# Decoder layer: sparse attention, gated linear attention, routed mixture of experts

A Trainium2 kernel in raw Bass, and a series of changes to it. Each change is traced through the code, then its result is given.

The kernel runs one decoder layer over 256 tokens of 1024 features, with one program per engine, and every dependence between engines is a named semaphore that one instruction increments and another engine awaits. SP loads the projection, compression and output weights through six `stage` slots, then streams expert weights through a ring of nine slots, each reloaded, after its first expert piece, only once its `used` count has risen. The tensor engine does the matmuls and transposes in eight PSUM banks, and ScalarE and VectorE evacuate, normalise and gate the results. Buffers are placed by hand, and late ones such as `ot`, `x1t` and `yout` reuse the bytes of earlier ones at `a_at` and `b_at`, so the semaphores must also order reuse. The experts run in a loop whose number of groups, three steps each, is loaded at run time.

## The inputs

The reference program's inputs, by name, type and shape:

~~~text
x: float32 [1, 256, 1024]
positions: int32 [1, 256]
norm1_g: float32 [1, 1024]
w_in: float32 [1, 1024, 2856]
nsa_q_norm_g: float32 [1, 64]
nsa_k_norm_g: float32 [1, 3, 64]
cmp_pos_k: float32 [1, 32, 64]
cmp_w1_k: float32 [1, 2048, 256]
cmp_w2_k: float32 [1, 256, 64]
cmp_pos_v: float32 [1, 32, 64]
cmp_w1_v: float32 [1, 2048, 256]
cmp_w2_v: float32 [1, 256, 64]
gla_w_gate: float32 [1, 16, 256]
gla_b_gate: float32 [1, 256]
gla_norm_g: float32 [1, 128]
w_out: float32 [1, 1024, 1024]
norm2_g: float32 [1, 1024]
w_router: float32 [1, 1024, 32]
b_router: float32 [1, 32]
w_gate_up: float32 [1, 32, 1024, 2048]
b_gate_up: float32 [1, 32, 2048]
w_down: float32 [1, 32, 1024, 1024]
b_down: float32 [1, 32, 1024]
~~~

## The kernel

This version passes the check below. Parts that the changes do not touch are left out, as marked.

~~~python
import math
import numpy as np
import concourse.bass as bass
from concourse import mybir
from contextlib import ExitStack
F32 = mybir.dt.float32
I32 = mybir.dt.int32
ALU = mybir.AluOpType
ACT = mybir.ActivationFunctionType
AX = mybir.AxisListType
P = 128
S, D = 256, 1024
NT = S // P
DK = D // P
DH = 64
HKV, G = 2, 4
HQ = HKV * G
NCMP, CST, CBL = 15, 16, 32
HID = 256
HKO = 32
NCW = HKO + NCMP
GH, DV, CH = 4, 128, 64
RANK = 16
GTAU = 16.0
E, TOPK, FF = 32, 4, 1024
CAP = 64
ROUNDS = S // CAP
EPS = 1e-6
NEG = -1e30
SCALE = DH ** -0.5
THETA, RD = 500000.0, 16
LIMIT, ALPHA = 7.0, 1.702
PROJ = [("w", 1024, 280), ("kv", 512, 512), ("q", 0, 512), ("gqk", 1304, 512), ("gv", 1816, 512), ("gr", 2344, 512)]
GLR_AT = 2328
NP = len(PROJ)
NF = NP + 4
NSLOT = 6
ORDER = (0, 1, 4, 6, 5, 7, 8, 2, 3)
NRING = len(ORDER)
NSTEP = 3
GROUPS = [-(-(E * (r + 1) - 2) // NSTEP) for r in range(ROUNDS)]
SLOTW = 512 * DK
PIECES = 6
UP_PIECES, DN_PIECES = 4, 2
UP_K, DN_K = DK // UP_PIECES, DK // DN_PIECES
PROJ_BANKS = [4, 5, 6, 7, 4, 5, 6, 7, 6, 7, 6, 7]
UNITS = [(0, 0, 0), (1, 0, 0), (0, 1, 0), (0, 1, 1), (1, 1, 0), (1, 1, 1)]
QUARTERS = [(0, 0), (1, 0), (0, 1), (1, 1)]
N_SMALL = 10
N_LATE = 7
N_CONST = 20
FILLER = -3e38
MAGIC = 12582912.0
TWO_PI = (6.28125, 0.0019340515136718750, 2 * math.pi - 6.28125 - 0.0019340515136718750)
PI32 = 3.1415925
RSQRT_SEED = 1597463007.0
def heads_of(u):
    return HQ if UNITS[u][1] == 0 else HQ // 2
def exps_to(u):
    return sum(heads_of(n) for n in range(u + 1))
def decoder_layer(nc, x, positions, norm1_g, w_in, nsa_q_norm_g, nsa_k_norm_g, cmp_pos_k, cmp_w1_k, cmp_w2_k,
# ... lines 62 to 64 left out
    with ctx:
        place = [(nc.sbuf_base + 31) // 32 * 32]
        def at(name, shape, dt, offset):
            return nc.alloc_sbuf_tensor_at(name, shape, dt, offset=offset)
        def sb(name, shape, dt=F32):
            words = int(np.prod(shape[1:]))
            t = at(name, shape, dt, place[0])
            place[0] += (words * 4 + 31) // 32 * 32
            return t
        stage = [sb(f"stage{i}", [P, SLOTW]) for i in range(NSLOT)]
        ident = sb("ident", [P, P])
        ones = sb("ones", [P, P])
        iota_i = sb("iota_i", [P, CAP], I32)
        iota_f = sb("iota_f", [P, CAP])
        posm = sb("posm", [P, NT, ROUNDS * E + 2])
        gates4 = sb("gates4", [P, NT, ROUNDS * E + 2])
        bias_t = sb("bias_t", [P, 2 * FF // P, E])
        rounds_f = sb("rounds_f", [P, 4])
        rounds_i = sb("rounds_i", [P, 1], I32)
        gt2 = sb("gt2", [P, 2 * DK])
        rs_y = sb("rs_y", [P, NT])
        xr = sb("xr", [P, NT, D])
        bdn = sb("bdn", [P, 512])
        gtt = sb("gtt", [P, S])
        spare = [place[0] + 4 * SLOTW * i for i in range(NRING - NSLOT)]
        stage += [at(f"stage{NSLOT + i}", [P, SLOTW], F32, o) for i, o in enumerate(spare)]
        spare_end = place[0] + 4 * SLOTW * len(spare)
        eb = sb("eb", [P, NT, 256])
        en = sb("en", [P, NT, 256])
        es = sb("es", [P, NT, 256])
        loga = sb("loga", [P, NT, 256])
# ... lines 96 to 113 left out
        qdt = sb("qdt", [P, 2, S])
        kdt = sb("kdt", [P, 2, S])
        ats = sb("ats", [P, 2, NT, 2, P])
        b_at = place[0]
        gv = sb("gv", [P, NT, 512])
        gr = sb("gr", [P, NT, 512])
        wrt = sb("wrt", [P, DK, E])
        brt = sb("brt", [P, E])
        stri = sb("stri", [P, P])
        st = sb("st", [P, 720])
        shared = place[0]
        xs = sb("xs", [P, DK, CAP])
        gu = sb("gu", [P, 2, 512])
        glu = sb("glu", [P, 4, 2, CAP])
        lin = sb("lin", [P, 4, 2, CAP])
        sig = sb("sig", [P, 4, 2, CAP])
        actf = sb("actf", [P, 4, 2, CAP])
        ys = sb("ys", [P, 512])
        onehot = sb("onehot", [P, NT, CAP])
# ... lines 133 to 172 left out
        sgr = at("sgr", [P, NT, 512], F32, shared)
        ot = at("ot", [P, DK, S], F32, a_at)
        gsq = at("gsq", [P, 2, 512], F32, shared + 4096)
        x1t = at("x1t", [P, DK, S], F32, b_at)
        sqx = gsq
        go = at("go", [P, NT, 512], F32, b_at)
        yout = at("yout", [P, NT, D], F32, a_at)
        qd, kd, kstate = eb, en, es
        banks = [ctx.enter_context(nc.psum_tensor(f"bank{i}", [P, 512], F32)) for i in range(8)]
        up_banks, down_bank, x_bank = banks[4:6], banks[6], banks[7]
        st_used = [0]
        def stc(*shape):
            n = int(np.prod(shape))
# ... lines 186 to 204 left out
        s = {n: ctx.enter_context(nc.semaphore("s_" + n)) for n in (
            "xin0 xin1 grows1 grows g1_full g1t xt_full xt ms_x rsx proj_full proj small const act dve rope sin "
            "late rows_full gains glrw glrt_full glrt bias_full bias z_full absz e1 loga b_full bexp dec qd qdt_full qdt at_full ats "
            "u_full sta sgr grg o_full gsq glaout kx_full kx post_full post tb h_full sigh hid ht_full hidt "
            "kc_full kcn kct_full kct gsg rn qt_full qt qr_ready qr_full qrt "
            "sc_full soft nmax pexp scaled pt_full pts pv_full cs_full csub cexp pc pct_full pct oc_half "
            "ot ot_late goT_full ot_gla wo_full x1 sqy sd x1t_full x1t rt_full msk ntop gexp gate gates4 pos_full cnt_full "
            "rounds gt_full gtt yout yout_act out "
            "stage0 stage1 stage2 stage3 stage4 stage5 stage6 stage7 stage8 "
            "used0 used1 used2 used3 used4 used5 used6 used7 used8 xfill xs_first xs oh gu_hi gu_lo up_t glu_in lin_in clamp lin_mul sigm "
            "actf onehot pgr pgw slots pgt ys comb tail0 tail1 tail2 tail3 ").split()}
        def split_k(w):
            return w.rearrange("(k p) n -> p k n", p=P)
        def front_slot(i):
            width = 280 + RANK if i == 0 else 512
            return stage[i % NSLOT][:, 0:DK * width].rearrange("p (k n) -> p k n", k=DK)
        def comp_slot(i):
            return stage[i % NSLOT][:, 0:16 * HID].rearrange("p (k n) -> p k n", k=16)
        def front_arrived(eng, i):
            eng.wait_ge(s[f"stage{i % NSLOT}"], 16 * (i // NSLOT + 1))
        def front_loads(i):
            return len(range(i, NF, NSLOT)) if i < NSLOT else 0
        def slot_of(c):
            return ORDER[c % NRING]
        def rounds_of(c, g):
            return c // NRING + 1 if g is None else g * 2 + (c // NRING + 1)
        def arrived(eng, c, g=None):
            i = slot_of(c)
            n = 16 * (front_loads(i) + c // NRING + 1)
            eng.wait_ge(s[f"stage{i}"], n if g is None else g * 32 + n)
        def consumed(eng, c, g=None):
            eng.wait_ge(s[f"used{slot_of(c)}"], rounds_of(c, g))
        def body_piece(r, j):
            return UP_PIECES + PIECES * r + j
        def piece_of(i, j):
            if j < UP_PIECES:
                return stage[i][:, 0:UP_K * 2 * FF].rearrange("p (k n) -> p k n", k=UP_K)
            return stage[i][:, 0:DN_K * D].rearrange("p (k n) -> p k n", k=DN_K)
        def bc(ap, n):
            return ap.unsqueeze(len(ap.shape)).to_broadcast(list(ap.shape) + [n])
        w_up_v = w_gate_up[0].rearrange("e (j p i) n -> p e j (i n)", p=P, i=UP_K)
        w_dn_v = w_down[0].rearrange("e (j p i) n -> p e j (i n)", p=P, i=DN_K)
        def place_for(i):
            return stage[i][:, 0:SLOTW]
        def features(ti, k):
            j, i = k // UP_K, k % UP_K
            return xr[:, ti, UP_K * P * j:UP_K * P * (j + 1)].rearrange("p (q i) -> p i q", i=UP_K)[:, i, :]
        def expert_source(e, j):
            if j < UP_PIECES:
                return w_up_v[:, e, j, :]
            return w_dn_v[:, e, j - UP_PIECES, :]
        def front_used(eng, i):
            if i < NP:
                eng.wait_ge(s["proj_full"], NT * (i + 1))
            elif i < NP + 2:
                eng.wait_ge(s["h_full"], i - NP + 1)
            else:
                eng.wait_ge(s["wo_full"], i - NP + 1)
        block = ctx.enter_context(nc.Block())
        @block.sync
        def _(sp):
            for ti in range(NT):
                sp.dma_start(xr[:, ti, :], x[0, ti * P:(ti + 1) * P, :]).then_inc(s[f"xin{ti}"], 16)
            w_in_v = split_k(w_in[0])
            for i in range(NF):
# ... lines 270 to 277 left out
                else:
                    m = i - NP - 2
                    src, dst = split_k(w_out[0])[:, :, 512 * m:512 * (m + 1)], front_slot(i)
                sp.dma_start(dst, src).then_inc(s[f"stage{i % NSLOT}"], 16)
                if i == 0:
                    sp.dma_start(front_slot(0)[:, :, 280:280 + RANK], w_in_v[:, :, GLR_AT:GLR_AT + RANK])\
                        .then_inc(s["glrw"], 16)
            for c in range(NRING):
                i = slot_of(c)
                if i < NSLOT:
                    front_used(sp, i + NSLOT * (front_loads(i) - 1))
                elif i == NSLOT:
                    sp.wait_ge(s["u_full"], 1)
                elif i == NSLOT + 1:
                    sp.wait_ge(s["o_full"], 1)
                else:
                    sp.wait_ge(s["oc_half"], 2)
                e, j = (0, c) if c < UP_PIECES else (1, c - UP_PIECES)
                if j >= UP_PIECES:
                    e -= 1
                sp.dma_start(place_for(i), expert_source(e, j)).then_inc(s[f"stage{i}"], 16)
            sp.wait_ge(s["rounds"], 1)
            groups = sp.value_load(rounds_i[0:1, 0:1], min_val=GROUPS[0], max_val=GROUPS[-1])
            def fetch(c, g, expert):
                j = (c - UP_PIECES) % PIECES
                i = slot_of(c)
                sp.wait_ge(s[f"used{i}"], g * 2 + c // NRING)
                sp.dma_start(place_for(i), expert_source(expert, j)).then_inc(s[f"stage{i}"], 16)
            with sp.Fori(0, groups) as g:
                experts = [sp.snap((g * NSTEP + d) % E, min_val=0, max_val=E - 1) for d in range(NSTEP + 2)]
                for c in range(NRING, NRING + NSTEP * PIECES):
                    r, j = (c - UP_PIECES) // PIECES, (c - UP_PIECES) % PIECES
                    fetch(c, g, experts[r + 1 if j < UP_PIECES else r])
            before = sp.snap((groups * NSTEP) % E, min_val=0, max_val=E - 1)
            this = sp.snap((groups * NSTEP + 1) % E, min_val=0, max_val=E - 1)
            fetch(body_piece(0, PIECES - 1), groups, before)
            for j in range(DN_PIECES):
                c = body_piece(0, PIECES) + j
                i = slot_of(c)
                sp.wait_ge(s[f"used{i}"], groups * 2 + c // NRING)
                for half in range(2):
                    part = slice(SLOTW // 2 * half, SLOTW // 2 * (half + 1))
                    sp.dma_start(place_for(i)[:, part], expert_source(this, UP_PIECES + j)[:, part])\
                        .then_inc(s[f"tail{2 * j + half}"], 16)
            for ti in range(NT):
                sp.wait_ge(s["yout"], ti + 1)
                sp.wait_ge(s["yout_act"], ti + 1)
                sp.dma_start(out[0, ti * P:(ti + 1) * P, :], yout[:, ti, :]).then_inc(s["out"], 16)
            sp.wait_ge(s["out"], 16 * NT)
        @block.gpsimd
        def _(pool):
            c = [0]
            def step(ins):
                c[0] += 1
                ins.then_inc(s["const"], 1)
                pool.wait_ge(s["const"], c[0])
            def select(t, compare_op, fill, base, pattern, mult):
                step(nc.gpsimd.affine_select(out=t, in_=t, compare_op=compare_op, fill=fill, base=base,
                                             pattern=pattern, channel_multiplier=mult))
            pool.dma_start(grows2[:], norm2_g[0].rearrange("(j q) -> j q", j=UP_PIECES)).then_inc(s["grows"], 16)
            step(nc.gpsimd.memset(ident[:], 0.0))
            select(ident[:], ALU.not_equal, 1.0, 0, [[-1, P]], 1)
# ... lines 340 to 383 left out
        def _(act):
            n_act = [0]
            def link(ins):
                n_act[0] += 1
                ins.then_inc(s["act"], 1)
                act.wait_ge(s["act"], n_act[0])
# ... lines 390 to 392 left out
                def scaled(dst, src):
                    return nc.scalar.activation(dst, src, ACT.Copy, scale=rs_x[:, ti:ti + 1])
# ... lines 395 to 419 left out
            def evac_pt(u):
                if u:
                    act.wait_ge(s["pv_full"], u)
                for h in range(HKV):
                    act.wait_ge(s["pt_full"], HKV * u + h + 1)
                    nc.scalar.copy(pt[:, h, :], banks[2 + h][:]).then_inc(s["pts"], 1)
# ... lines 426 to 482 left out
            act.wait_ge(s["qr_full"], 3)
            nc.scalar.copy(kst[:], banks[4][:].rearrange("p (b t) -> p b t", b=2)).then_inc(s["qrt"], 1)
            exps(0)
            act.wait_ge(s["ht_full"], 1)
            nc.scalar.copy(hidt[:], banks[5][:, 0:2 * (CH + NCW)].rearrange("p (k n) -> p k n", k=2)).then_inc(s["hidt"], 1)
            exps(1)
            evac_pt(0)
# ... lines 490 to 492 left out
            nc.scalar.copy(kct[0:DH, :], banks[5][0:DH, 384:384 + NCMP])
            nc.scalar.copy(kct[DH:P, :], banks[5][0:DH, 384 + HKO:384 + NCW]).then_inc(s["kct"], 1)
            evac(8)
            for n, t in enumerate((qdt, kdt)):
                act.wait_ge(s["qdt_full"], n + 1)
                nc.scalar.copy(t[:], banks[2 + n][:].rearrange("p (h t) -> p h t", h=2)).then_inc(s["qdt"], 1)
            exps(3)
            evac_pt(2)
# ... lines 501 to 514 left out
            evac_pt(5)
            act.wait_ge(s["pv_full"], 6)
            for ti in range(NT):
                act.wait_ge(s["pct_full"], ti + 1)
                nc.scalar.copy(pt[0:DH, ti, :], banks[2 + ti][0:DH, :]).then_inc(s["pct"], 1)
            act.wait_ge(s["oc_half"], 2)
            for half in range(2):
                nc.scalar.copy(ot[:, 2 * half:2 * half + 2, 0:P],
                               banks[4][:, S * half:S * (half + 1)].rearrange("p (k t) -> p k t", k=2)).then_inc(s["ot"], 1)
            for par in range(2):
                act.wait_ge(s["o_full"], 1)
                nc.scalar.activation(gsq[:, par, :], banks[6 + par][:], ACT.Square).then_inc(s["gsq"], 1)
            for ti in range(NT):
                act.wait_ge(s["goT_full"], ti + 1)
                nc.scalar.copy(ot[:, 4:DK, ti * P:(ti + 1) * P], banks[4 + ti][:].rearrange("p (k t) -> p k t", k=4))\
                    .then_inc(s["ot_gla"], 1)
            def square(q):
                m, ti = QUARTERS[q]
                act.wait_ge(s["x1"], q + 1)
                if q == 0:
                    act.wait_ge(s["glaout"], 1)
                nc.scalar.activation(sqx[:, m, :], xr[:, ti, 512 * m:512 * (m + 1)], ACT.Square,
                                     accum_out=ms2[:, ti, m:m + 1]).then_inc(s["sqy"], 1)
            def root(ti):
                act.wait_ge(s["sd"], 2 * ti + 1)
                nc.scalar.activation(sd_y[:, ti:ti + 1], ms2[:, ti, 1:2], ACT.Sqrt, scale=1.0 / D,
                                     bias=half_y[:, ti:ti + 1]).then_inc(s["sd"], 1)
            def x1t_evac(q):
                m, ti = QUARTERS[q]
                act.wait_ge(s["x1t_full"], q + 1)
                nc.scalar.copy(x1t[:, 4 * m:4 * m + 4, ti * P:(ti + 1) * P],
                               banks[4 + q][:].rearrange("p (k t) -> p k t", k=4)).then_inc(s["x1t"], 1)
            square(0)
            x1t_evac(0)
            square(1)
            act.wait_ge(s["sqy"], 2)
            root(0)
            act.wait_ge(s["sqy"], 1)
            x1t_evac(1)
            square(2)
            x1t_evac(2)
            act.wait_ge(s["sqy"], 2)
            square(3)
            act.wait_ge(s["sqy"], 4)
            root(1)
            x1t_evac(3)
            act.wait_ge(s["ntop"], 1)
            nc.scalar.activation(gate, lgr, ACT.Exp).then_inc(s["gexp"], 1)
            def glu_out(c, g=None):
                consumed(act, c, g)
                nc.scalar.copy(gu[:, 0, :].rearrange("p (i q) -> p q i", i=DN_K),
                               up_banks[0][:].rearrange("p (q i) -> p q i", i=DN_K)).then_inc(s["gu_hi"], 1)
            def down_out(c, g=None):
                consumed(act, c, g)
                nc.scalar.copy(ys[:], down_bank[:]).then_inc(s["ys"], 1)
            def slots_out(n):
                act.wait_ge(s["slots"], n + 1)
                nc.scalar.copy(pgt[:], x_bank[:, 0:S]).then_inc(s["pgt"], 1)
            def gate_of(n):
                act.wait_ge(s["clamp"], 2 * n + 1)
                nc.scalar.activation(sig[:], glu[:], ACT.Sigmoid, scale=ALPHA).then_inc(s["sigm"], 1)
# ... lines 576 to 599 left out
        def _(dve):
            n_dve = [0]
            V = nc.vector
            def link(ins):
                n_dve[0] += 1
                ins.then_inc(s["dve"], 1)
                dve.wait_ge(s["dve"], n_dve[0])
            def newton(a, r, w):
                link(V.tensor_tensor(w, r, r, ALU.mult))
                link(V.scalar_tensor_tensor(out=w, in0=w, scalar=-0.5, in1=a, op0=ALU.mult, op1=ALU.mult))
                return V.scalar_tensor_tensor(out=r, in0=w, scalar=1.5, in1=r, op0=ALU.add, op1=ALU.mult)
            def rsqrt(a, r, w):
                link(V.tensor_scalar(r.bitcast(I32), a.bitcast(I32), 1, None, ALU.arith_shift_right))
                link(V.tensor_scalar(r.bitcast(I32), r.bitcast(I32), -1.0, RSQRT_SEED, ALU.mult, ALU.add))
                link(newton(a, r, w))
                link(newton(a, r, w))
                return newton(a, r, w)
            def place_of(tensor, it, *shape):
                v = tensor[:, :, bass.ds(it, 1)]
                if len(shape) == 1:
                    return v.to_broadcast([P, NT, CAP])
                return v.unsqueeze(3).to_broadcast([P, NT, 2, CAP])
            def slots_of(n):
                if n == 1:
                    return iota_f[:].unsqueeze(1).to_broadcast([P, NT, CAP])
                return iota_f[:].unsqueeze(1).unsqueeze(1).to_broadcast([P, NT, 2, CAP])
            def one_hot(it):
                V.tensor_tensor(onehot[:], slots_of(1), place_of(posm, it, 1), ALU.is_equal).then_inc(s["oh"], 1)
                dve.wait_ge(s["oh"], it + 1)
                V.tensor_tensor(onehot[:], onehot[:], bc(rs_y[:], CAP), ALU.mult).then_inc(s["onehot"], 1)
            def rows_in(n, first=False):
                dve.wait_ge(s["xfill"], n + 1)
                x_rows = x_bank[:].rearrange("p (k n) -> p k n", k=DK)
                if first:
                    V.tensor_tensor(xs[:, 0:4, :], x_rows[:, 0:4, :], bc(gt2[:, DK:DK + 4], CAP), ALU.mult)\
                        .then_inc(s["xs_first"], 1)
                    V.tensor_tensor(xs[:, 4:DK, :], x_rows[:, 4:DK, :], bc(gt2[:, DK + 4:2 * DK], CAP), ALU.mult)\
                        .then_inc(s["xs"], 1)
                else:
                    V.tensor_tensor(xs[:], x_rows, bc(gt2[:, DK:2 * DK], CAP), ALU.mult).then_inc(s["xs"], 1)
# ... lines 640 to 738 left out
            def soft(u):
                br, ti, half = UNITS[u]
                keys = P * (ti + 1)
                per = 512 // keys
                dve.wait_ge(s["sc_full"], u + 1)
                mask = cmask[:, 2 * P - keys:2 * P] if ti == 0 else cmask[:]
                if u > 1:
                    dve.wait_ge(s["pt_full"], HKV * (u - 1))
                for h in range(HKV):
                    V.tensor_tensor(pb[:, u % 2, h, :].rearrange("p (g k) -> p g k", g=per),
                                    banks[h][:].rearrange("p (g k) -> p g k", g=per),
                                    mask.unsqueeze(1).to_broadcast([P, per, keys]), ALU.add).then_inc(s["soft"], 1)
                dve.wait_ge(s["soft"], HKV * (u + 1))
                link(V.reduce_max(smax[:, u, 0:heads_of(u)], pb[:, u % 2].rearrange("p h (g k) -> p (h g) k", g=per), AX.X))
                V.tensor_scalar(smax[:, u, 0:heads_of(u)], smax[:, u, 0:heads_of(u)], -SCALE, None, ALU.mult)\
                    .then_inc(s["nmax"], 1)
            def weigh(u):
                br, ti, half = UNITS[u]
                per = heads_of(u) // HKV
                dve.wait_ge(s["pexp"], exps_to(u))
                co = scoef[:, u, 0:heads_of(u)]
                link(V.reciprocal(co, sden[:, u, 0:heads_of(u)]))
                link(V.tensor_tensor(co.rearrange("p (h g) -> p h g", h=HKV), co.rearrange("p (h g) -> p h g", h=HKV),
                                     gates[:, ti, :, 1 + br].rearrange("p (h g) -> p h g", h=HKV)
                                     [:, :, per * half:per * (half + 1)], ALU.mult))
                v = pb[:, u % 2].rearrange("p h (g k) -> p (h g) k", g=per)
                V.tensor_tensor(v, v, bc(co, 512 // per), ALU.mult).then_inc(s["scaled"], 1)
# ... lines 766 to 783 left out
            link(V.tensor_scalar(ms_k[0:NCW, :], ms_k[0:NCW, :], 1.0 / DH, EPS, ALU.mult, ALU.add))
            link(rsqrt(ms_k[0:NCW, :], rs_k[0:NCW, :], nw_k[0:NCW, :]))
            V.scalar_tensor_tensor(out=kcn[:], in0=kcn[:], scalar=rs_k[0:NCW, :], in1=gk0[:],
                                   op0=ALU.mult, op1=ALU.mult).then_inc(s["kcn"], 1)
            weigh(1)
            soft(2)
            weigh(2)
            soft(3)
            weigh(3)
            soft(4)
            for par in range(2):
                dve.wait_ge(s["at_full"], 1)
                V.tensor_tensor(ats[:, par].rearrange("p t h n -> p (t h) n"),
                                banks[2 + par][:].rearrange("p (a n) -> p a n", a=4),
                                tri[:].unsqueeze(1).to_broadcast([P, 4, P]), ALU.mult).then_inc(s["ats"], 1)
            weigh(4)
            soft(5)
            dve.wait_ge(s["u_full"], 1)
            dve.wait_ge(s["dec"], 1)
            for ci in range(3):
                u = banks[2 + ci % 2][:, (ci // 2) * 256:(ci // 2) * 256 + 256].rearrange("p (h d) -> p h d", h=2)
                if ci == 0:
                    last = V.tensor_copy(sta[:, :, 0, :], u)
# ... lines 807 to 845 left out
            last.then_inc(s["pc"], 1)
            dve.wait_ge(s["sgr"], 1)
            link(V.scalar_tensor_tensor(out=gr[:], in0=sgr[:], scalar=1.0, in1=gr[:], op0=ALU.add, op1=ALU.mult))
            gr4 = gr[:].rearrange("p t (h d) -> p (t h) d", h=GH)
            V.tensor_tensor(gr4, gr4, glag[:].unsqueeze(1).to_broadcast([P, NT * GH, DV]), ALU.mult).then_inc(s["grg"], 1)
            dve.wait_ge(s["oc_half"], 2)
            V.tensor_copy(ot[:, 0:4, P:S], banks[5][:].rearrange("p (k t) -> p k t", k=4)).then_inc(s["ot_late"], 1)
            msv = ms_g.rearrange("p t (h r) -> p t h r", r=2)
            for par in range(2):
                dve.wait_ge(s["gsq"], par + 1)
                last = V.tensor_reduce(msv[:, :, :, par], gsq[:, par, :].rearrange("p (t h d) -> p t h d", t=2, h=2),
                                       AX.X, ALU.add)
            link(last)
# ... lines 859 to 870 left out
            def residual(q):
                m, ti = QUARTERS[q]
                dve.wait_ge(s["wo_full"], q + 1)
                cols = slice(512 * m, 512 * (m + 1))
                V.tensor_tensor(xr[:, ti, cols], banks[2 * ti + m][:], xr[:, ti, cols], ALU.add).then_inc(s["x1"], 1)
            def half_square(ti):
                dve.wait_ge(s["sqy"], 2 * ti + 1)
                V.tensor_scalar(half_y[:, ti:ti + 1], ms2[:, ti, 0:1], 1.0 / D, EPS, ALU.mult, ALU.add).then_inc(s["sd"], 1)
            def root(ti):
                c = slice(ti, ti + 1)
                dve.wait_ge(s["sqy"], 2 * ti + 2)
                dve.wait_ge(s["sd"], 2 * ti + 1)
                link(V.scalar_tensor_tensor(out=ms_y[:, c], in0=ms2[:, ti, 1:2], scalar=1.0 / D, in1=half_y[:, c],
                                            op0=ALU.mult, op1=ALU.add))
                dve.wait_ge(s["sd"], 2 * ti + 2)
                link(V.reciprocal(rs_y[:, c], sd_y[:, c]))
                link(newton(ms_y[:, c], rs_y[:, c], nw_y[:, c]))
            def choose(ti):
                dve.wait_ge(s["rt_full"], ti + 1)
                link(V.scalar_tensor_tensor(out=lg[:, ti, 0:E], in0=banks[4 + ti][:, 0:E],
                                            scalar=rs_y[:, ti:ti + 1], in1=brt[:], op0=ALU.mult, op1=ALU.add))
# ... lines 892 to 933 left out
            for r in range(ROUNDS):
                last = V.tensor_copy(gates4[:, :, r * E:(r + 1) * E], gate)
            last.then_inc(s["gates4"], 1)
            dve.wait_ge(s["gates4"], 1)
            def lin_out(c, g=None):
                consumed(dve, c, g)
                V.tensor_copy(gu[:, 1, :].rearrange("p (i q) -> p q i", i=DN_K),
                              up_banks[1][:].rearrange("p (q i) -> p q i", i=DN_K)).then_inc(s["gu_lo"], 1)
            def swiglu(n, behind=False):
                bias = bias_t[:].rearrange("p (a b c) e -> p a c b e", a=2, b=2)[:, :, :, :, bass.ds(n % E, 1)]
                for a, dst, told in ((0, glu, "glu_in"), (1, lin, "lin_in")):
                    dve.wait_ge(s["up_t"], n * 2 + (a + 1))
                    V.tensor_tensor(dst[:], up_banks[a][:].rearrange("p (c b n) -> p c b n", c=4, b=2),
                                    bias[:, a].to_broadcast([P, 4, 2, CAP]), ALU.add).then_inc(s[told], 1)
                dve.wait_ge(s["glu_in"], n + 1)
                V.tensor_scalar(glu[:], glu[:], LIMIT, None, ALU.min).then_inc(s["clamp"], 1)
                dve.wait_ge(s["lin_in"], n + 1)
                V.tensor_scalar(lin[:], lin[:], LIMIT, -LIMIT, ALU.min, ALU.max).then_inc(s["clamp"], 1)
                dve.wait_ge(s["clamp"], n * 2 + 2)
                V.scalar_tensor_tensor(out=lin[:], in0=lin[:], scalar=1.0, in1=glu[:], op0=ALU.add, op1=ALU.mult)\
                    .then_inc(s["lin_mul"], 1)
                dve.wait_ge(s["lin_mul"], n + 1)
                dve.wait_ge(s["sigm"], n + 1)
                if behind:
                    consumed(dve, body_piece(0, PIECES - 1), groups)
                V.tensor_tensor(actf[:], lin[:], sig[:], ALU.mult).then_inc(s["actf"], 1)
            def slot_gates(n):
                V.tensor_tensor(pgr[:], slots_of(2), place_of(posm, n, 1, 1), ALU.is_equal).then_inc(s["pgr"], 1)
                dve.wait_ge(s["pgr"], n + 1)
                V.tensor_tensor(pgw[:], pgr[:], place_of(gates4, n, 1, 1), ALU.mult).then_inc(s["pgw"], 1)
            lin_out(UP_PIECES - 1)
            rows_in(1)
            one_hot(2)
            slot_gates(0)
            swiglu(0)
            dve.wait_ge(s["rounds"], 1)
            groups = dve.value_load(rounds_i[0:1, 0:1], min_val=GROUPS[0], max_val=GROUPS[-1])
            with dve.Fori(0, groups) as g:
                for r in range(NSTEP):
                    it = dve.snap(g * NSTEP + (r + 1), min_val=1, max_val=ROUNDS * E - 2)
                    lin_out(body_piece(r, UP_PIECES - 1), g)
                    rows_in(it + 1)
                    one_hot(it + 2)
                    dve.wait_ge(s["slots"], it)
                    slot_gates(it)
                    swiglu(it)
            last_step = dve.snap(groups * NSTEP + 1, min_val=E - 1, max_val=ROUNDS * E - 1)
            lin_out(body_piece(0, UP_PIECES - 1), groups)
            dve.wait_ge(s["slots"], last_step)
            slot_gates(last_step)
            swiglu(last_step, behind=True)
            for ti in range(NT):
                dve.wait_ge(s["comb"], last_step * NT + (ti + 1))
                V.tensor_copy(yout[:, ti, 512:D], banks[2 * ti + 1][:]).then_inc(s["yout"], 1)
        @block.tensor
        def _(pe):
            mm, tp = nc.tensor.matmul, nc.tensor.transpose
            pe.wait_ge(s["const"], 2)
            for ti in range(NT):
                pe.wait_ge(s[f"xin{ti}"], 16)
                for half in range(2):
                    for k in range(4):
                        c = 4 * half + k
                        last = tp(banks[2 * ti + half][:, k * P:(k + 1) * P], xr[:, ti, c * P:(c + 1) * P], ident[:])
                    last.then_inc(s["xt_full"], 1)
                if ti == 0:
                    pe.wait_ge(s["grows1"], 16)
                    tp(banks[4][:, 0:DK], grows[:], ident[0:DK, 0:DK]).then_inc(s["g1_full"], 1)
            pe.wait_ge(s["xt"], 4)
            def project(n, part=None):
                name, c0, width = PROJ[n // NT]
                piece, ti = n // NT, n % NT
                width += RANK * (name == "w")
                if part != 1:
                    front_arrived(pe, piece)
                    if piece == 0:
                        pe.wait_ge(s["glrw"], 16)
                    if n in (0, 1):
                        pe.wait_ge(s["g1t"], 1)
                    elif n in (4, 5):
                        pe.wait_ge(s["proj"], n - 3)
                    elif n in (6, 7):
                        pe.wait_ge(s["proj"], n - 3)
                    elif n in (8, 9):
                        pe.wait_ge(s["qd"], n - 7)
                    elif n in (10, 11):
                        pe.wait_ge(s["proj"], n - 3)
                for k in range(DK) if part is None else range(4 * part, 4 * part + 4):
                    last = mm(banks[PROJ_BANKS[n]][:, 0:width], xt[:, k, ti * P:(ti + 1) * P],
                              front_slot(piece)[:, k, 0:width], start=k == 0, stop=k == DK - 1)
                if part != 0:
                    last.then_inc(s["proj_full"], 1)
            def pair(ti, g):
                return rr[:, ti, HKV * g:HKV * (g + 1), :]
            def heads_turned(ti, b, told):
                for g in range(G):
                    last = tp(b[:, g * P:(g + 1) * P], pair(ti, g), ident[:])
                last.then_inc(s[told], 1)
            def hidden(first, end):
                for k in range(first, end):
                    for c in range(2):
                        last = mm(banks[3][CH * c:CH * c + NCW, 0:HID], tb[:, c, k, :],
                                  comp_slot(NP + c)[:, k, :], start=k == 0, stop=k == 15)
                return last
            def scores(u):
# ... lines 1039 to 1041 left out
                if u:
                    pe.wait_ge(s["soft"], HKV * u)
                for n in range(per):
                    g = per * half + n
# ... lines 1046 to 1078 left out
            for ti in range(NT):
                last = tp(banks[0][0:RANK, ti * P:(ti + 1) * P], gt[:, ti, 24:24 + RANK], ident[:])
            last.then_inc(s["glrt_full"], 1)
            project(3)
            pe.wait_ge(s["small"], 16 * N_SMALL)
            pe.wait_ge(s["const"], 4)
            mm(banks[3][:, 0:4 * DH + DV + E], ones[0:1, :], vecs[:], start=True, stop=True)
            pe.wait_ge(s["grows"], 16)
            for i in range(UP_K):
                last = tp(banks[3][:, 448 + UP_PIECES * i:448 + UP_PIECES * (i + 1)],
                          grows2.rearrange("j (q i) -> j i q", i=UP_K)[:, i, :], ident[0:UP_PIECES, 0:UP_PIECES])
            last.then_inc(s["rows_full"], 1)
            for k in range(2 * FF // P):
                rows = brow[:].rearrange("e (a q i) -> e a i q", q=P, i=DN_K)[:, k // DN_K, k % DN_K, :]
                last = tp(banks[1][:, k * E:(k + 1) * E], rows, ident[0:E, 0:E])
            last.then_inc(s["bias_full"], 1)
            pe.wait_ge(s["glrt"], 1)
            for ti in range(NT):
# ... lines 1097 to 1217 left out
            turned(4)
            pe.wait_ge(s["soft"], HKV * 6)
            for ti in range(NT):
                for g in range(G):
# ... lines 1222 to 1229 left out
            for ti in range(NT):
                for hp in range(2):
                    for par in range(2):
                        h = 2 * hp + par
                        c0 = (2 * ti + hp) * DV
                        mm(banks[6 + par][:, c0:c0 + DV], ats[:, par, ti, hp, :], gv[:, ti, h * DV:(h + 1) * DV],
                           start=ti == 0 and hp == 0, stop=True, skip_group_check=True)
            def state_part(hp):
                for ti in range(NT):
                    c0 = (2 * ti + hp) * DV
                    for j in range(2):
                        ci = 2 * ti + j
                        if ci:
                            for par in range(2):
                                last = mm(banks[6 + par][64 * j:64 * j + 64, c0:c0 + DV],
                                          qdt[par * 64:par * 64 + 64, hp, ti * P + 64 * j:ti * P + 64 * j + 64],
                                          sta[par * 64:par * 64 + 64, hp, ci - 1, :], start=False, stop=True,
                                          skip_group_check=True)
                return last
            values(5)
            pe.wait_ge(s["pc"], 1)
            for ti in range(NT):
                for g in range(G):
                    last = tp(banks[2 + ti][0:DH, g * P:(g + 1) * P], pcs[:, ti, g, :], ident[:])
                last.then_inc(s["pct_full"], 1)
            state_part(0)
            state_part(1).then_inc(s["o_full"], 1)
            pe.wait_ge(s["pct"], 2)
            for swap in range(2):
                for a in range(2):
                    for ti in range(NT):
                        h = ti ^ swap
                        last = mm(banks[4 + ti][a * DH:(a + 1) * DH, h * 256:(h + 1) * 256],
                                  vcs[h * HKO:h * HKO + NCMP, :],
                                  pt[h * HKO:h * HKO + NCMP, ti, :].rearrange("p (g a q) -> p a g q", a=2, q=P)[:, a],
                                  start=False, stop=True, skip_group_check=True)
                last.then_inc(s["oc_half"], 1)
                pe.wait_ge(s["oc_half"], swap + 1)
            def project_out(q, first, end):
                m, ti = QUARTERS[q]
                i = NP + 2 + m
                front_arrived(pe, i)
                for k in range(first, end):
                    last = mm(banks[2 * ti + m][:], ot[:, k, ti * P:(ti + 1) * P], front_slot(i)[:, k, :],
                              start=k == 0, stop=k == DK - 1)
                if end == DK:
                    last.then_inc(s["wo_full"], 1)
            pe.wait_ge(s["ot"], 1)
            project_out(0, 0, 2)
            pe.wait_ge(s["ot"], 2)
            project_out(0, 2, 4)
            project_out(1, 0, 4)
            pe.wait_ge(s["ot_late"], 1)
            project_out(2, 0, 4)
            project_out(3, 0, 4)
            for ti in range(NT):
                pe.wait_ge(s["glaout"], ti + 1)
                for k in range(4):
                    last = tp(banks[4 + ti][:, k * P:(k + 1) * P], go[:, ti, k * P:(k + 1) * P], ident[:])
                last.then_inc(s["goT_full"], 1)
            def rows_turned(q):
                m, ti = QUARTERS[q]
                pe.wait_ge(s["x1"], q + 1)
                for c in range(4):
                    last = tp(banks[4 + q][:, c * P:(c + 1) * P], features(ti, 4 * m + c), ident[:])
                last.then_inc(s["x1t_full"], 1)
            def route(ti):
                pe.wait_ge(s["x1t"], 2 * ti + 2)
                for k in range(DK):
                    last = mm(banks[4 + ti][:, 0:E], x1t[:, k, ti * P:(ti + 1) * P], wrt[:, k, :],
                              start=k == 0, stop=k == DK - 1)
                last.then_inc(s["rt_full"], 1)
            def gated_bias():
                for r in range(4):
                    mm(banks[r][:], gtt[r * E:(r + 1) * E, (r // 2) * P:(r // 2 + 1) * P], bdn[r * E:(r + 1) * E, :],
                       start=False, stop=True, skip_group_check=True)
            def keep_rows(ti):
                for m in range(2):
                    mm(banks[2 * ti + m][:], ident[:], xr[:, ti, 512 * m:512 * (m + 1)], start=True, stop=True)
            pe.wait_ge(s["ot_gla"], 1)
            project_out(0, 4, DK)
            pe.wait_ge(s["ot_gla"], 2)
            project_out(1, 4, DK)
            rows_turned(0)
# ... lines 1314 to 1319 left out
            route(1)
            pe.wait_ge(s["x1"], 4)
            keep_rows(0)
            pe.wait_ge(s["msk"], 2)
# ... lines 1324 to 1353 left out
            def slots(n):
                pe.wait_ge(s["pgw"], n + 1)
                for ti in range(NT):
                    last = tp(x_bank[:, ti * P:(ti + 1) * P], pgw[:, ti].rearrange("p a n -> p (a n)"), ident[:])
                last.then_inc(s["slots"], 1)
            def turn(n):
                for a, told in ((0, "gu_hi"), (1, "gu_lo")):
                    pe.wait_ge(s[told], n + 1)
                    for c in range(4):
                        last = tp(up_banks[a][:, c * P:(c + 1) * P], gu[:, a, c * P:(c + 1) * P], ident[:])
                    last.then_inc(s["up_t"], 1)
# ... lines 1365 to 1401 left out
            def down(r, g, it):
                pe.wait_ge(s["actf"], it)
                for j in range(DN_PIECES):
                    c = body_piece(r, UP_PIECES + j)
                    arrived(pe, c, g)
                    down_rows(j, slot_of(c), 0, DN_K).then_inc(s[f"used{slot_of(c)}"], 1)
# ... lines 1408 to 1433 left out
def kernel(x, positions, norm1_g, w_in, nsa_q_norm_g, nsa_k_norm_g, cmp_pos_k, cmp_w1_k, cmp_w2_k,
# ... lines 1435 to 1448 left out
    aps = [nc.dram_tensor(n, a.shape, mybir.dt.from_np(a.dtype), kind="ExternalInput").ap() for n, a in arrays.items()]
    y = nc.dram_tensor("y", (1, S, D), F32, kind="ExternalOutput").ap()
# ... lines 1451 to 1454 left out
~~~

## The check

Each version is built for the chip and then run in the instruction-level simulator with its race detector on. The run must end, and the outputs must be finite and agree with the reference within bounds. A version can fail by a data race (a PSUM bank conflict among them), a semaphore race, a deadlock, NaN or inf, wrong values, a read of memory that it has not written, or a refusal by the build. The simulator fills memory that was never written with NaN and refuses most reads of bytes that still belong to an earlier tile.

## Change 1, to the kernel above

~~~diff
--- before.py
+++ after.py
@@ -787,8 +787,8 @@
                                    op0=ALU.mult, op1=ALU.mult).then_inc(s["kcn"], 1)
             weigh(1)
             soft(2)
+            soft(3)
             weigh(2)
-            soft(3)
             weigh(3)
             soft(4)
             for par in range(2):
@@ -796,8 +796,8 @@
                 V.tensor_tensor(ats[:, par].rearrange("p t h n -> p (t h) n"),
                                 banks[2 + par][:].rearrange("p (a n) -> p a n", a=4),
                                 tri[:].unsqueeze(1).to_broadcast([P, 4, P]), ALU.mult).then_inc(s["ats"], 1)
+            soft(5)
             weigh(4)
-            soft(5)
             dve.wait_ge(s["u_full"], 1)
             dve.wait_ge(s["dec"], 1)
             for ci in range(3):
@@ -849,7 +849,7 @@
             gr4 = gr[:].rearrange("p t (h d) -> p (t h) d", h=GH)
             V.tensor_tensor(gr4, gr4, glag[:].unsqueeze(1).to_broadcast([P, NT * GH, DV]), ALU.mult).then_inc(s["grg"], 1)
             dve.wait_ge(s["oc_half"], 2)
-            V.tensor_copy(ot[:, 0:4, P:S], banks[5][:].rearrange("p (k t) -> p k t", k=4)).then_inc(s["ot_late"], 1)
+            V.tensor_copy(ot[:, 0:4, P:S], banks[5][:].rearrange("p (k t) -> p k t", k=4)).then_inc(s["ot"], 1)
             msv = ms_g.rearrange("p t (h r) -> p t h r", r=2)
             for par in range(2):
                 dve.wait_ge(s["gsq"], par + 1)
~~~

The change moves `soft(3)` before `weigh(2)` and `soft(5)` before `weigh(4)`, and makes the Vector copy into `ot[:, 0:4, P:S]` increment `ot` instead of `ot_late`. Two things are to be checked: whether `sc_full` and `pt_full` reach the counts the moved `soft` calls await without needing the later `weigh`, and whether each tensor-block wait on `ot` and `ot_late` is met by the writes it guards.

`soft(3)` waits for `sc_full` at 4 and, by `HKV * (u - 1)`, for `pt_full` at 4; `soft(5)` waits for 6 and 8. `evac_pt` counts two of `pt_full` per unit, so 4 covers units 0 and 1, and 8 covers units 0 to 3. `scores(3)` and `scores(5)` wait for `soft` at 6 and 10, which earlier `soft` calls supply. The moved calls write `pb[:, 1]`, while `weigh(2)` and `weigh(4)` work on `pb[:, 0]`. These counts themselves ask nothing of the later `weigh`; the order in which the tensor block calls `scores` and `turned` lies in lines left out.

`ot` now takes three increments: two from ScalarE's copies into columns `0:P`, one from VectorE's copy into `P:S`. All start from `oc_half` at 2, on two engines that nothing orders there. `pe.wait_ge(s["ot"], 1)` guards `project_out(0, 0, 2)`, which reads `ot[:, 0:2, 0:P]`. VectorE can supply that 1 while ScalarE has written nothing, so the wait is a semaphore race.

As a second fault, `pe.wait_ge(s["ot_late"], 1)` has lost the increment it counted, but the tensor queue meets the wait on `ot` first.

Verdict: it fails with a semaphore race.

Result: the version failed with a semaphore race.

~~~text
SemaphoreRace: PE (I-2083) waits for semaphore $181 s_ot >= 1, which can be met by DVE (I-1140) (incremented it to 1) and also by Activation (I-620) (incremented it to 2), Activation (I-621) (incremented it to 3): on hardware the wait may pass after either.
~~~

## Change 2, to the kernel above

~~~diff
--- before.py
+++ after.py
@@ -1274,14 +1274,9 @@
                               start=k == 0, stop=k == DK - 1)
                 if end == DK:
                     last.then_inc(s["wo_full"], 1)
-            pe.wait_ge(s["ot"], 1)
-            project_out(0, 0, 2)
             pe.wait_ge(s["ot"], 2)
-            project_out(0, 2, 4)
-            project_out(1, 0, 4)
-            pe.wait_ge(s["ot_late"], 1)
-            project_out(2, 0, 4)
-            project_out(3, 0, 4)
+            for q in range(4):
+                project_out(q, 0, 4)
             for ti in range(NT):
                 pe.wait_ge(s["glaout"], ti + 1)
                 for k in range(4):
~~~

The change replaces the staged waits on `ot` and `ot_late` with one wait for `ot` at 2, followed by `project_out(q, 0, 4)` for all four quarters. Two things are to be checked: whether each bank's sum opens once at `k == 0` and is continued by its later `project_out` call, and whether `ot[:, 0:4, P:S]` is written before quarters 2 and 3 read it.

`QUARTERS` sends the four sums to `banks[2 * ti + m]`, which is banks 0, 1, 2 and 3 in turn. Each `project_out(q, 0, 4)` sets `start` only at `k == 0`, and the printed later calls `project_out(0, 4, DK)` and `project_out(1, 4, DK)` begin at `k` 4 without it. Each sum has a bank to itself, so one start clears no other sum. The new loop leaves the opening of the sums as it was.

`pe.wait_ge(s["ot"], 2)` counts ScalarE's two copies, which write `ot[:, 0:2, 0:P]` and `ot[:, 2:4, 0:P]`. Quarters 0 and 1 have `ti` 0 and read those columns. Quarters 2 and 3 have `ti` 1 and read `ot[:, k, 128:256]`, which VectorE's copy into `ot[:, 0:4, P:S]` writes; its increment goes to `ot_late`.

After its `oc_half` waits and before the first matmul of quarter 2 into `banks[2]`, the tensor block waits only for `ot` at 2 and, through `front_arrived`, `stage2` and `stage3` at 32. VectorE's copy stands behind the `sgr` wait and two multiplies of `gr`, and ScalarE does not wait for it. The matmul can read `ot` before the copy writes it, a data race on `ot`.

Verdict: it fails with a data race.

Result: the version failed with a data race.

~~~text
RaceCondition: Single-core race (core 0)
READ(ot_141) without proper synchronization with prior op WRITE(ot_141) which is DVE instruction #202, but this READ is only synchronized with DVE instructions through #199.
Prior Instruction I-1140 : DVE TensorCopy wait:S[s_oc_half]>=2 out=[dt.float32@ot_141_set+128:[[2048, 128], [256, 4], [1, 128]]] in=[dt.float32@bank5_set:[[512, 128], [1, 512]]]  update:S[s_ot_late]++1
Current Instruction I-2094 :  PE Matmult wait:S[s_stage2]>=32 out=[dt.float32@bank2_set:[[512, 128], [1, 512]]] in=[dt.float32@stage2_51_set:[[4096, 128], [1, 512]], dt.float32@ot_141_set+128:[[2048, 128], [1, 128]]] start_tensor_calc=True stop_tensor_calc=False tile_size=(128, 128) tile_position=(0, 0) 
~~~

## Change 3, to the kernel above

This one passes the check and is taken as given; later changes start from it.

~~~diff
--- before.py
+++ after.py
@@ -35,12 +35,14 @@
 NP = len(PROJ)
 NF = NP + 4
 NSLOT = 6
-ORDER = (0, 1, 4, 6, 5, 7, 8, 2, 3)
+ORDER = (0, 1, 4, 6, 5, 7, 8, 2, 3, 9)
 NRING = len(ORDER)
-NSTEP = 3
+NSTEP = 5
 GROUPS = [-(-(E * (r + 1) - 2) // NSTEP) for r in range(ROUNDS)]
+NPOS = NSTEP * GROUPS[-1] + 3
 SLOTW = 512 * DK
 PIECES = 6
+USES = NSTEP * PIECES // NRING
 UP_PIECES, DN_PIECES = 4, 2
 UP_K, DN_K = DK // UP_PIECES, DK // DN_PIECES
 PROJ_BANKS = [4, 5, 6, 7, 4, 5, 6, 7, 6, 7, 6, 7]
@@ -76,8 +78,8 @@
         ones = sb("ones", [P, P])
         iota_i = sb("iota_i", [P, CAP], I32)
         iota_f = sb("iota_f", [P, CAP])
-        posm = sb("posm", [P, NT, ROUNDS * E + 2])
-        gates4 = sb("gates4", [P, NT, ROUNDS * E + 2])
+        posm = sb("posm", [P, NT, NPOS])
+        gates4 = sb("gates4", [P, NT, NPOS])
         bias_t = sb("bias_t", [P, 2 * FF // P, E])
         rounds_f = sb("rounds_f", [P, 4])
         rounds_i = sb("rounds_i", [P, 1], I32)
@@ -86,7 +88,7 @@
         xr = sb("xr", [P, NT, D])
         bdn = sb("bdn", [P, 512])
         gtt = sb("gtt", [P, S])
-        spare = [place[0] + 4 * SLOTW * i for i in range(NRING - NSLOT)]
+        spare = [place[0] + 4 * SLOTW * i for i in range(NRING - NSLOT - 1)]
         stage += [at(f"stage{NSLOT + i}", [P, SLOTW], F32, o) for i, o in enumerate(spare)]
         spare_end = place[0] + 4 * SLOTW * len(spare)
         eb = sb("eb", [P, NT, 256])
@@ -117,12 +119,15 @@
         b_at = place[0]
         gv = sb("gv", [P, NT, 512])
         gr = sb("gr", [P, NT, 512])
+        stage.append(at(f"stage{NRING - 1}", [P, SLOTW], F32, a_at))
+        assert place[0] == a_at + 4 * SLOTW
         wrt = sb("wrt", [P, DK, E])
         brt = sb("brt", [P, E])
         stri = sb("stri", [P, P])
         st = sb("st", [P, 720])
         shared = place[0]
         xs = sb("xs", [P, DK, CAP])
+        yout_at = place[0]
         gu = sb("gu", [P, 2, 512])
         glu = sb("glu", [P, 4, 2, CAP])
         lin = sb("lin", [P, 4, 2, CAP])
@@ -176,7 +181,7 @@
         x1t = at("x1t", [P, DK, S], F32, b_at)
         sqx = gsq
         go = at("go", [P, NT, 512], F32, b_at)
-        yout = at("yout", [P, NT, D], F32, a_at)
+        yout = at("yout", [P, NT, D], F32, yout_at)
         qd, kd, kstate = eb, en, es
         banks = [ctx.enter_context(nc.psum_tensor(f"bank{i}", [P, 512], F32)) for i in range(8)]
         up_banks, down_bank, x_bank = banks[4:6], banks[6], banks[7]
@@ -210,8 +215,8 @@
             "sc_full soft nmax pexp scaled pt_full pts pv_full cs_full csub cexp pc pct_full pct oc_half "
             "ot ot_late goT_full ot_gla wo_full x1 sqy sd x1t_full x1t rt_full msk ntop gexp gate gates4 pos_full cnt_full "
             "rounds gt_full gtt yout yout_act out "
-            "stage0 stage1 stage2 stage3 stage4 stage5 stage6 stage7 stage8 "
-            "used0 used1 used2 used3 used4 used5 used6 used7 used8 xfill xs_first xs oh gu_hi gu_lo up_t glu_in lin_in clamp lin_mul sigm "
+            "stage0 stage1 stage2 stage3 stage4 stage5 stage6 stage7 stage8 stage9 "
+            "used0 used1 used2 used3 used4 used5 used6 used7 used8 used9 xfill xs_first xs oh gu_hi gu_lo up_t glu_in lin_in clamp lin_mul sigm "
             "actf onehot pgr pgw slots pgt ys comb tail0 tail1 tail2 tail3 ").split()}
         def split_k(w):
             return w.rearrange("(k p) n -> p k n", p=P)
@@ -227,11 +232,11 @@
         def slot_of(c):
             return ORDER[c % NRING]
         def rounds_of(c, g):
-            return c // NRING + 1 if g is None else g * 2 + (c // NRING + 1)
+            return c // NRING + 1 if g is None else g * USES + (c // NRING + 1)
         def arrived(eng, c, g=None):
             i = slot_of(c)
             n = 16 * (front_loads(i) + c // NRING + 1)
-            eng.wait_ge(s[f"stage{i}"], n if g is None else g * 32 + n)
+            eng.wait_ge(s[f"stage{i}"], n if g is None else g * (16 * USES) + n)
         def consumed(eng, c, g=None):
             eng.wait_ge(s[f"used{slot_of(c)}"], rounds_of(c, g))
         def body_piece(r, j):
@@ -290,8 +295,10 @@
                     sp.wait_ge(s["u_full"], 1)
                 elif i == NSLOT + 1:
                     sp.wait_ge(s["o_full"], 1)
+                elif i == NSLOT + 2:
+                    sp.wait_ge(s["oc_half"], 2)
                 else:
-                    sp.wait_ge(s["oc_half"], 2)
+                    sp.wait_ge(s["rt_full"], NT)
                 e, j = (0, c) if c < UP_PIECES else (1, c - UP_PIECES)
                 if j >= UP_PIECES:
                     e -= 1
@@ -301,20 +308,18 @@
             def fetch(c, g, expert):
                 j = (c - UP_PIECES) % PIECES
                 i = slot_of(c)
-                sp.wait_ge(s[f"used{i}"], g * 2 + c // NRING)
+                sp.wait_ge(s[f"used{i}"], g * USES + c // NRING)
                 sp.dma_start(place_for(i), expert_source(expert, j)).then_inc(s[f"stage{i}"], 16)
             with sp.Fori(0, groups) as g:
                 experts = [sp.snap((g * NSTEP + d) % E, min_val=0, max_val=E - 1) for d in range(NSTEP + 2)]
                 for c in range(NRING, NRING + NSTEP * PIECES):
                     r, j = (c - UP_PIECES) // PIECES, (c - UP_PIECES) % PIECES
                     fetch(c, g, experts[r + 1 if j < UP_PIECES else r])
-            before = sp.snap((groups * NSTEP) % E, min_val=0, max_val=E - 1)
             this = sp.snap((groups * NSTEP + 1) % E, min_val=0, max_val=E - 1)
-            fetch(body_piece(0, PIECES - 1), groups, before)
             for j in range(DN_PIECES):
                 c = body_piece(0, PIECES) + j
                 i = slot_of(c)
-                sp.wait_ge(s[f"used{i}"], groups * 2 + c // NRING)
+                sp.wait_ge(s[f"used{i}"], groups * USES + c // NRING)
                 for half in range(2):
                     part = slice(SLOTW // 2 * half, SLOTW // 2 * (half + 1))
                     sp.dma_start(place_for(i)[:, part], expert_source(this, UP_PIECES + j)[:, part])\
@@ -970,14 +975,14 @@
             groups = dve.value_load(rounds_i[0:1, 0:1], min_val=GROUPS[0], max_val=GROUPS[-1])
             with dve.Fori(0, groups) as g:
                 for r in range(NSTEP):
-                    it = dve.snap(g * NSTEP + (r + 1), min_val=1, max_val=ROUNDS * E - 2)
+                    it = dve.snap(g * NSTEP + (r + 1), min_val=1, max_val=NSTEP * GROUPS[-1])
                     lin_out(body_piece(r, UP_PIECES - 1), g)
                     rows_in(it + 1)
                     one_hot(it + 2)
                     dve.wait_ge(s["slots"], it)
                     slot_gates(it)
                     swiglu(it)
-            last_step = dve.snap(groups * NSTEP + 1, min_val=E - 1, max_val=ROUNDS * E - 1)
+            last_step = dve.snap(groups * NSTEP + 1, min_val=E - 1, max_val=NSTEP * GROUPS[-1] + 1)
             lin_out(body_piece(0, UP_PIECES - 1), groups)
             dve.wait_ge(s["slots"], last_step)
             slot_gates(last_step)
~~~

## Change 4, on top of change 3

~~~diff
--- before.py
+++ after.py
@@ -308,7 +308,7 @@
             def fetch(c, g, expert):
                 j = (c - UP_PIECES) % PIECES
                 i = slot_of(c)
-                sp.wait_ge(s[f"used{i}"], g * USES + c // NRING)
+                sp.wait_ge(s[f"used{i}"], g * 2 + c // NRING)
                 sp.dma_start(place_for(i), expert_source(expert, j)).then_inc(s[f"stage{i}"], 16)
             with sp.Fori(0, groups) as g:
                 experts = [sp.snap((g * NSTEP + d) % E, min_val=0, max_val=E - 1) for d in range(NSTEP + 2)]
~~~

The change makes the wait in `fetch` count `g * 2` uses of a slot per group in place of `g * USES`. Two things are to be checked: whether that count implies, in every group, that the slot's previous piece has been consumed before the load overwrites it, and whether the loads counted by `arrived` on each `stage` semaphore correspond to the piece the tensor block then reads.

Thirty pieces per group over ten slots make `USES` 3. Loading piece `c` in group `g` is safe after `g * 3 + c // 10` uses of its slot, and the wait now asks for `g * 2 + c // 10`. Group 0 is unchanged. In group 1, which runs because `GROUPS[0]` is 6, `c` = 10 waits for `used0` at 3 in place of 4. Piece 30 was fetched into slot 0 on that same 3, so the wait already holds. The load queued just before, `c` = 39, waited for `used9` at 3, which covers that slot's pieces up to 29 and says nothing of piece 30. Piece 30 is `body_piece(4, 2)`, an up piece whose matmuls read `stage0`; the load can write `stage0` while they read it, a data race.

`arrived` asks for 16 * (2 + 1 + 1) + 48 = 112 for that load, the seventh into slot 0, so the totals agree. Piece 30 asks for 96, which says nothing of a seventh load already in flight. The Trainium skill's page "DMA: Bandwidth & Descriptors" adds that two DMAs in flight on one semaphore can fill each other's count.

Verdict: it fails with a data race.

Result: the version failed with a data race.

~~~text
RaceCondition: Single-core race (core 0)
WRITE(stage0_49) without proper synchronization with prior op READ(stage0_49) which is PE instruction #896, but this WRITE is only synchronized with PE instructions through #895. The current op is SDMA packets on HWDGE queue of SP (qSPDynamicHW) engines 0,1,2,3,4,5,6,7,8,9,10,11,12,13,14,15 (#53 on engine 0).
Prior Instruction I-2921 :  PE Matmult wait:S[s_stage0]>=R[PE_tmp_2918] out=[dt.float32@bank4_set:[[512, 64], [1, 512]]] in=[dt.float32@stage0_49_set:[[4096, 128], [1, 512]], dt.float32@xs_96_set+256:[[512, 128], [1, 64]]] start_tensor_calc=False stop_tensor_calc=False tile_size=(128, 64) tile_position=(0, 0) 
[cut]
~~~
